# Seven-product scheme extended to the last feature pair of the first two FFN thirds, with new storage for its left-hand sums, a uniform down-projection order and two more early weight mixes

A Trainium2 kernel in Tile, reviewed for correctness before it was run.

## The reference

~~~python
import math
import jax, jax.numpy as jnp
from jax import lax
import numpy as np
D_MODEL = 2048
BATCH = 1
SEQ = 256
DEPTH = 1
MIX_WIDTH = D_MODEL
HEAD_DIM = 128
ATTN_WIDTH = MIX_WIDTH // 2
ATTN_HEADS = ATTN_WIDTH // HEAD_DIM
POOL_WIDTH = MIX_WIDTH - ATTN_WIDTH
POOL_WINDOWS = (2, 4, 8, 16)
POOL_GROUPS = len(POOL_WINDOWS)
POOL_GROUP_WIDTH = POOL_WIDTH // POOL_GROUPS
IN_WIDTH = 3 * ATTN_WIDTH + POOL_WIDTH
MOBA_BLOCK = 256
MOBA_TOPK = 3
Q_CHUNK = 64
REL_BUCKETS = 32
REL_MAX_DIST = 1024
D_FF = 256 * ((8 * D_MODEL // 3 + 255) // 256)
CONV_WIDTH = 3
EPS = 1e-6
NEG = -1e30
kernel_name = 'hybrid_moba_pool_convffn'
def rms_norm(x, g):
    xf = x.astype(jnp.float32)
    y = xf * lax.rsqrt(jnp.mean(xf * xf, axis=-1, keepdims=True) + EPS)
    return (y * g.astype(jnp.float32)).astype(x.dtype)
def rel_bucket(dist):
    n = jnp.maximum(dist, 0)
    max_exact = REL_BUCKETS // 2
    nf = jnp.maximum(n, max_exact).astype(jnp.float32)
    large = max_exact + (jnp.log(nf / max_exact) / math.log(REL_MAX_DIST / max_exact)
                         * (REL_BUCKETS - max_exact)).astype(jnp.int32)
    large = jnp.minimum(large, REL_BUCKETS - 1)
    return jnp.where(n < max_exact, n, large)
def moba_attention(q, k, v, rel_bias):
    B, H, S, Dh = q.shape
    nb = -(-S // MOBA_BLOCK)
    S_pad = nb * MOBA_BLOCK
    pad = ((0, 0), (0, 0), (0, S_pad - S), (0, 0))
    q, k, v = jnp.pad(q, pad), jnp.pad(k, pad), jnp.pad(v, pad)
    K = min(MOBA_TOPK, nb)
    kb = k.reshape(B, H, nb, MOBA_BLOCK, Dh)
    vb = v.reshape(B, H, nb, MOBA_BLOCK, Dh)
    k_mean = jnp.mean(kb.astype(jnp.float32), axis=3)
    gate = jnp.einsum('bhsd,bhnd->bhsn', q.astype(jnp.float32), k_mean)
    q_blk = jnp.arange(S_pad) // MOBA_BLOCK
    past = jnp.arange(nb)[None, :] < q_blk[:, None]
    gate = jnp.where(past, gate, NEG)
    _, sel = lax.top_k(gate, K)
    n_chunks = S_pad // Q_CHUNK
    sel_chunks = sel.reshape(B, H, n_chunks, Q_CHUNK, K).transpose(2, 0, 1, 3, 4)
    b_idx = jnp.arange(B)[:, None, None, None]
    h_idx = jnp.arange(H)[None, :, None, None]
    offs = jnp.arange(MOBA_BLOCK)
    scale = Dh ** -0.5
    def chunk(args):
        c, sel_c = args
        q0 = c * Q_CHUNK
        own = q0 // MOBA_BLOCK
        qc = lax.dynamic_slice_in_dim(q, q0, Q_CHUNK, axis=2)
        q_pos = q0 + jnp.arange(Q_CHUNK)
        k_sel = kb[b_idx, h_idx, sel_c]
        v_sel = vb[b_idx, h_idx, sel_c]
        s_sel = jnp.einsum('bhqd,bhqnkd->bhqnk', qc, k_sel).astype(jnp.float32) * scale
        kpos_sel = sel_c[..., None] * MOBA_BLOCK + offs
        bias_sel = rel_bias[h_idx[..., None], rel_bucket(q_pos[:, None, None] - kpos_sel)]
        valid = (sel_c < own)[..., None]
        s_sel = jnp.where(valid, s_sel + bias_sel.astype(jnp.float32), NEG)
        s_sel = s_sel.reshape(B, H, Q_CHUNK, K * MOBA_BLOCK)
        k_own = lax.dynamic_index_in_dim(kb, own, axis=2, keepdims=False)
        v_own = lax.dynamic_index_in_dim(vb, own, axis=2, keepdims=False)
        s_own = jnp.einsum('bhqd,bhkd->bhqk', qc, k_own).astype(jnp.float32) * scale
        dist_own = q_pos[:, None] - (own * MOBA_BLOCK + offs)[None, :]
        bias_own = rel_bias[:, rel_bucket(dist_own)].astype(jnp.float32)
        s_own = jnp.where(dist_own >= 0, s_own + bias_own, NEG)
        probs = jax.nn.softmax(jnp.concatenate([s_sel, s_own], axis=-1), axis=-1)
        p_sel = probs[..., :K * MOBA_BLOCK].reshape(
            B, H, Q_CHUNK, K, MOBA_BLOCK).astype(v.dtype)
        p_own = probs[..., K * MOBA_BLOCK:].astype(v.dtype)
        return (jnp.einsum('bhqnk,bhqnkd->bhqd', p_sel, v_sel)
                + jnp.einsum('bhqk,bhkd->bhqd', p_own, v_own))
    outs = lax.map(chunk, (jnp.arange(n_chunks), sel_chunks))
    out = outs.transpose(1, 0, 3, 2, 4).reshape(B, S_pad, H * Dh)
    return out[:, :S]
def multiscale_pool(p, pool_w, pool_scale):
    B, S, C = p.shape
    pf = p.astype(jnp.float32)
    csum = jnp.concatenate([jnp.zeros((B, 1, C), jnp.float32), jnp.cumsum(pf, axis=1)], axis=1)
    t = jnp.arange(S)
    outs = []
    for g, w in enumerate(POOL_WINDOWS):
        sl = slice(g * POOL_GROUP_WIDTH, (g + 1) * POOL_GROUP_WIDTH)
        cg = csum[:, :, sl]
        start = jnp.maximum(t + 1 - w, 0)
        count = jnp.minimum(t + 1, w).astype(jnp.float32)[None, :, None]
        mixed = (cg[:, 1:] - cg[:, start]) / count - pf[:, :, sl]
        outs.append(jnp.einsum('bsc,cd->bsd', mixed.astype(p.dtype), pool_w[g]))
    return jnp.concatenate(outs, axis=-1) * pool_scale
def conv_ffn(h, w_up, conv_w, conv_b, w_down):
    u = h @ w_up
    S = u.shape[1]
    u_pad = jnp.pad(u, ((0, 0), (CONV_WIDTH - 1, 0), (0, 0)))
    y = conv_b
    for i in range(CONV_WIDTH):
        y = y + conv_w[i] * u_pad[:, i:i + S]
    gate, val = jnp.split(y, 2, axis=-1)
    return (jax.nn.silu(gate) * val) @ w_down
def setup_inputs(seed: int = 0) -> dict:
    key = jax.random.key(seed)
    ks = jax.random.split(key, 16)
    f32 = jnp.float32
    nrm = lambda k, shape, s: jax.random.normal(k, shape, f32) * s
    return {
        'x': nrm(ks[0], (BATCH, SEQ, D_MODEL), 1.0),
        'attn_norm_g': 1.0 + nrm(ks[1], (DEPTH, D_MODEL), 0.02),
        'w_in': nrm(ks[2], (DEPTH, D_MODEL, IN_WIDTH), D_MODEL ** -0.5),
        'q_norm_g': 1.0 + nrm(ks[3], (DEPTH, HEAD_DIM), 0.02),
        'k_norm_g': 1.0 + nrm(ks[4], (DEPTH, HEAD_DIM), 0.02),
        'rel_bias': nrm(ks[5], (ATTN_HEADS, REL_BUCKETS), 0.5),
        'pool_w': nrm(ks[6], (DEPTH, POOL_GROUPS, POOL_GROUP_WIDTH, POOL_GROUP_WIDTH), POOL_GROUP_WIDTH ** -0.5),
        'pool_scale': 1.0 + nrm(ks[7], (DEPTH, POOL_WIDTH), 0.1),
        'w_out': nrm(ks[8], (DEPTH, MIX_WIDTH, D_MODEL), MIX_WIDTH ** -0.5),
        'ffn_norm_g': 1.0 + nrm(ks[9], (DEPTH, D_MODEL), 0.02),
        'w_up': nrm(ks[10], (DEPTH, D_MODEL, 2 * D_FF), D_MODEL ** -0.5),
        'conv_w': nrm(ks[11], (DEPTH, CONV_WIDTH, 2 * D_FF), CONV_WIDTH ** -0.5),
        'conv_b': nrm(ks[12], (DEPTH, 2 * D_FF), 0.01),
        'w_down': nrm(ks[13], (DEPTH, D_FF, D_MODEL), D_FF ** -0.5),
    }
def reference(x, attn_norm_g, w_in, q_norm_g, k_norm_g, rel_bias, pool_w, pool_scale,
              w_out, ffn_norm_g, w_up, conv_w, conv_b, w_down):
    B, S, _ = x.shape
    def heads(t):
        return t.reshape(B, S, ATTN_HEADS, HEAD_DIM).transpose(0, 2, 1, 3)
    for l in range(DEPTH):
        h = rms_norm(x, attn_norm_g[l])
        proj = h @ w_in[l]
        q, k, v, p = jnp.split(proj, [ATTN_WIDTH, 2 * ATTN_WIDTH, 3 * ATTN_WIDTH], axis=-1)
        q = rms_norm(heads(q), q_norm_g[l])
        k = rms_norm(heads(k), k_norm_g[l])
        a = moba_attention(q, k, heads(v), rel_bias)
        m = multiscale_pool(p, pool_w[l], pool_scale[l])
        x = x + jnp.concatenate([a, m], axis=-1) @ w_out[l]
        x = x + conv_ffn(rms_norm(x, ffn_norm_g[l]), w_up[l], conv_w[l], conv_b[l], w_down[l])
    return x
_drawn_inputs = setup_inputs
def setup_inputs(seed=0):
    import zlib
    import numpy as np
    out = dict(_drawn_inputs(seed))
    spreads = {}
    factors = {'attn_norm_g': 4.403, 'q_norm_g': 8.0, 'k_norm_g': 8.0, 'ffn_norm_g': 4.177, 'conv_b': 8.0}
    for name, (base, spread) in spreads.items():
        noise = np.random.default_rng([zlib.crc32(name.encode()), seed]).standard_normal(out[name].shape)
        drawn = base * np.exp(spread * noise) if base else spread * noise
        out[name] = __import__('jax').numpy.asarray(drawn.astype(out[name].dtype))
    for name, factor in factors.items():
        out[name] = (out[name] * factor).astype(out[name].dtype)
    return out
~~~

## The kernel before

This version passed the check below.

Parts that the change does not touch are left out, as marked.

~~~python
from contextlib import ExitStack
import numpy as np
import concourse.bass as bass
import concourse.tile as tile
from concourse import mybir
from concourse._compat import with_exitstack
F32 = mybir.dt.float32
F32R = mybir.dt.float32r
AF = mybir.ActivationFunctionType
OP = mybir.AluOpType
AX = mybir.AxisListType
P = 128
D = 2048
S = 256
NT = S // P
HD = 128
NH = 8
KT = D // P
DFF = 5632
NF = DFF // P
WINDOWS = (2, 4, 8, 16)
EPS = 1e-6
NEG = -1e30
L = 384
CH = 2048
HALF = CH // 2
AHEAD = 5
FROM = 36
AFTER_DOWN = (97, 145)
RAWS = 4
C_FFN, C_PS, C_QG, C_KG, C_CW, C_CB = 0, 16, 24, 25, 26, 26 + 3 * 2 * NF
NPAR = C_CB + 2 * NF
OK = (0, 4, 12, 8)
WOFF = ((32, 32), (16, 36))
THIRDS = ((0, 8), (8, 16), (16, 22))
SEVEN = 2 * (((1, 2, 3, 4, 5, 6), (1, 2, 3, 4, 5, 6, 7)),) + (((0, 1, 2, 3, 4), (0, 1, 2, 3)),)
EARLY = (37, 38, 40, 42, 44)
PLACES = ((2, 2.5, 3, 3.5, 4, 4.5, 5, 6, 6.5), (0, 0.5, 1, 1.5, 2, 2.5, 3, 4, 4.5, 5, 6, 6.5), (0, 0.5, 1, 1.5, 2, 2.5, 3, 3.5, 4))
def out_order(blocks, pools):
    a, b, *rest = blocks
    return [a[0], a[1], pools[0], b[0], pools[1], b[1], *a[2:], *b[2:]] + [h for c in rest for h in c]
def down_order(size, sevens, nb):
    return [*sevens, *(j for j in range(size) if j not in sevens)] if nb else list(range(size))
def plan():
    rows = [(k, i) for i, k in enumerate(24 * ["tok"] + 25 * ["feat"])]
    makes, t = list(EARLY), 0
    for (g0, g1), sevens, places in zip(THIRDS, SEVEN, PLACES):
        c = rows[-1][1] + 1
        makes += [len(rows) + 4 * int(p) + (5 if p % 1 else 2) for p in places]
        rows += [("feat", c + i) for i in range(4 * (g1 - g0))]
        c = rows[-1][1] + 1
        for nb in range(2):
            for i, j in enumerate(down_order(g1 - g0, sevens[nb], nb)):
                seven = j in sevens[nb]
                if seven:
                    rows.append(("sum", t))
                    t += 1
                rows.append(("rest" if seven else "tok", c + nb * (g1 - g0) + i))
    assert len(makes) == t, (len(makes), t)
    return rows, makes
def bucket(n):
    if n < 16:
# ... lines 63 to 68 left out
def layer(ctx: ExitStack, tc: tile.TileContext, xT, wts, mix, par, rel_d, ident_d, icnt_d, out):
    nc = tc.nc
    ctx.enter_context(tc.manual_schedule())
    keep = ctx.enter_context(tc.tile_pool(name="keep", bufs=1))
    wpool = ctx.enter_context(tc.tile_pool(name="wpool", bufs=3))
    mm = ctx.enter_context(tc.tile_pool(name="mm", bufs=2, space=bass.MemoryType.PSUM))
    sm = ctx.enter_context(tc.tile_pool(name="sm", bufs=2, space=bass.MemoryType.PSUM))
    dram = ctx.enter_context(tc.tile_pool(name="dram", bufs=1, space=bass.MemoryType.DRAM))
    ectx = ExitStack()
    early = ectx.enter_context(tc.tile_pool(name="early", bufs=1))
    def acc(name):
        return mm.tile([P, 2, 512], F32, name=name, tag="acc")
    def aux(name):
        return mm.tile([P, 512], F32, name=name, tag="aux", bufs=2)
    def small(name):
        return sm.tile([P, 512], F32, name=name, tag="small")
    pv = keep.tile([P, NPAR], F32, name="pv")
# ... lines 86 to 89 left out
    mixed = [dram.tile([P, CH], F32, name=f"mixed{i}", tag=f"mixed{i}") for i in range(len(makes))]
    order = [r for c in range(len(rows)) for r in [c] + [("make", i) for i, m in enumerate(makes) if m == c]][4:]
    def width(c):
        return 1536 if rows[c][0] == "rest" else CH
    late, free, place = {}, [f"raw{i}" for i in range(RAWS)], {}
    def raw_tile(c):
        tag = place[c] = free.pop(0)
        pool = wpool if tag != f"raw{RAWS}" else late["pool"]
        return pool.tile([P, CH], F32, name="raw", tag=tag, bufs=1)
    def load(c, lo=0, n=None, queue=None):
        if c not in raws:
            raws[c] = raw_tile(c)
        if isinstance(c, tuple):
            src, n = mix[c[1]], CH
        else:
# ... lines 105 to 108 left out
    def split_piece(c, lo, n):
        if c not in wparts:
            wparts[c] = high_tile(c), low_tile(c)
        wh, wl = (w[:, lo:lo + n] for w in wparts[c])
        w = raws[c][:, lo:lo + n]
        nc.scalar.activation(wh, w, AF.Copy)
        nc.vector.tensor_tensor(wl, w, wh.bitcast(F32), op=OP.subtract)
    def high_tile(c):
        o = WOFF[rows[c][0] == "feat"][0]
        return wpool.tile([P, CH + 64], F32R, name="wh", tag="wh", bufs=4)[:, o:o + CH]
    def low_tile(c):
        o = WOFF[rows[c][0] == "feat"][1]
        return wpool.tile([P, CH + 64], F32R, name="wl", tag="wl")[:, o:o + CH]
# ... lines 122 to 128 left out
    def high(c):
        wparts[c] = w, = (high_tile(c)[:, :width(c)],)
        nc.scalar.activation(w, raws[c][:, :width(c)], AF.Copy)
    def low(c):
        wh, = wparts[c]
        wl = low_tile(c)[:, :width(c)]
        nc.vector.tensor_tensor(wl, raws[c][:, :width(c)], wh.bitcast(F32), op=OP.subtract)
        wparts[c] = wh, wl
        release(c)
    def make(i):
# ... lines 139 to 143 left out
        nc.sync.dma_start(mixed[i], r)
        later(2, lambda: refill(("make", i)))
    def half(u):
        c, k = where[u]
        parts = wparts.pop(c) if k else wparts[c]
        return tuple(w[:, k * HALF:(k + 1) * HALF] for w in parts)
    def release(c):
        raws.pop(c)
        refill(c)
    def refill(c):
        free.append(place.pop(c))
        load_next()
    def load_next():
        if order:
            c = order.pop(0)
            if not isinstance(c, tuple) and c < KT // 2:
                load_xT(2 * c, 2 * c + 2)
            load(c)
    def val_half(u, ps):
        ks = (u,) if u < KT - 2 else (KT - 2, KT - 1)
        parts = [half(k) for k in ks] if u < KT - 1 else st.pop("val")
        if u == KT - 2:
            st["val"] = parts
        if u == 0:
            (wh, wl), = parts
            for lo, n in FIRST:
                b, ws = lo // 512, slice(lo, lo + n)
                for a, w in ((0, wh), (1, wh), (0, wl)):
                    for t in range(NT):
                        nc.tensor.matmul(ps[b][:, t, lo % 512:lo % 512 + n], xh[:, 0, a, t * P:(t + 1) * P], w[:, ws],
                                         start=(a == 0 and w is wh and lo % 512 == 0), stop=False,
                                         skip_group_check=True)
            return
        for b in (0, 1) if u < KT - 2 else (u - KT + 2,):
            for k, (wh, wl) in zip(ks, parts):
                for t in range(NT):
                    ws, ts = slice(b * 512, (b + 1) * 512), slice(t * P, (t + 1) * P)
                    for n, (a, w) in enumerate(((0, wh), (0, wl), (1, wh))):
                        nc.tensor.matmul(ps[b][:, t, :], xh[:, k, a, ts], w[:, ws], start=False,
                                         stop=(k == KT - 1 and n == 2), skip_group_check=True)
    def tok_half(u, act, k0, ps, first, last):
        wh, wl = half(u)
        for k in range(2):
            for t in range(NT):
                ws, ts = slice(k * 512, (k + 1) * 512), slice(t * P, (t + 1) * P)
                for n, (a, w) in enumerate(((0, wh), (0, wl), (1, wh))):
                    nc.tensor.matmul(ps[:, t, :], act[:, k0 + k, a, ts], w[:, ws],
                                     start=(first and k == 0 and n == 0),
# ... lines 192 to 214 left out
    xh = keep.tile([P, KT, 2, S], F32R, name="xh", tag="h")
    xboth = keep.tile([P, KT + 2 * KT * S], F32, name="xboth", tag="c")
    xin = xboth[:, KT:KT + KT * S].rearrange("p (k t) -> p k t", t=S)
    xsq = xboth[:, KT + KT * S:].rearrange("p (a n) -> p a n", a=4)
    ident = keep.tile([P, P], F32, name="ident")
    ones = keep.tile([P, P], F32, name="ones")
# ... lines 221 to 230 left out
    PAD = 16
    rel = early.tile([NH, 32], F32, name="rel")
    rsb = early.tile([NH, L], F32, name="rsb", tag="e", bufs=3)
    icnt = early.tile([P, 4, 16], F32, name="icnt")
    v = early.tile([P, NT, NH * HD], F32, name="v")
    pa = [early.tile([P, 2, PAD + S], F32, name=f"pa{i}") for i in range(3)]
# ... lines 237 to 246 left out
    FIRST = ((0, 256), (256, 256), (512, 512))
# ... lines 248 to 275 left out
    band = dram.tile([NH, 32, L], F32, name="band")
# ... lines 277 to 290 left out
    def bias_tile(h0, queue):
        t = early.tile([P, 4, S], F32, name="T", tag="T")
# ... lines 293 to 297 left out
    def rsqrt(dst, t, n, pool, tag):
        s, r = tag if isinstance(tag, tuple) else (pool.tile([P, n], F32, name="rs" + i, tag=tag + i)
# ... lines 300 to 307 left out
    def row_scale(dst, sq, pool):
        ps = small("ps_row")
        nc.tensor.matmul(ps[:, :S], ones, sq, start=True, stop=True)
        t = pool.tile([P, S], F32, name="trow", tag="trow")
# ... lines 312 to 315 left out
    qs = keep.tile([P, 1], F32, name="qs")
    e1 = keep.tile([P, NT], F32, name="e1")
    rrow = keep.tile([P, S], F32, name="rrow", tag="rrow")
# ... lines 319 to 322 left out
    def stats1():
        sq = xsq[:, 0, :S]
        t1 = early.tile([P, NT], F32, name="t1")
# ... lines 326 to 333 left out
    def raw_heads(ps, name):
        n = early.tile([P, NT * 4, HD], F32, name=name + "n", tag="hn", bufs=3)
        nc.scalar.activation(n, ps.rearrange("p t (h d) -> p (t h) d", d=HD), AF.Copy)
        return n
    def head_norm(n, name):
        sq = early.tile([P, NT * 4, HD], F32, name="sq", tag="sq")
        nc.scalar.activation(sq, n, AF.Square)
        m = early.tile([P, NT * 4], F32, name="m", tag="m")
# ... lines 342 to 345 left out
        r = early.tile([P, NT * 4], F32, name="hr", tag="hr")
# ... lines 347 to 349 left out
    def turn(src, name, n):
        x = early.tile([P, 4, n, 32], F32, name=name + "x", tag="hn" if n == 8 else "ex", bufs=3 if n == 8 else 2)
        nc.vector.transpose(x.rearrange("p j n b -> p n j b"), src.rearrange("p (n j b) -> p n j b", j=4, b=32))
        return x, dram.tile([P, 4 * n * 32], F32, name=name + "d", tag=name + "d")
# ... lines 354 to 362 left out
    def head_T(d, name, tag):
        dst = early.tile([P, 4, NT * 4, 32], F32, name=name, tag=tag, bufs=3 if tag == "hn" else 1)
        land(dst, d, NT * 4, nc.gpsimd if tag == "hn" else nc.sync)
        return dst
    def gains(b):
        q = early.tile([P, NT * 4, 4, 32], F32, name="qT", tag="qT")
# ... lines 369 to 371 left out
    HALVES = ((0, slice(0, P)), (1, slice(P, L)))
    def scores(h, qT, kT, T):
# ... lines 374 to 378 left out
        e = early.tile([P, L], F32, name="e", tag="e", bufs=3)
        mx = early.tile([P, 4], F32, name="mx", tag="mx", bufs=3)
# ... lines 381 to 397 left out
    def probs_T(h):
        d = hst[h]
        eT = early.tile([P, 4, 3, 32], F32, name="eT", tag="eT", bufs=3)
        land(eT, d, 3, nc.gpsimd)
        hst[h] = eT
    def head_out(h):
# ... lines 404 to 409 left out
        if "cat" not in st:
            st["cat"] = keep.tile([P, KT, 2, S], F32R, name="cat", tag="c")
# ... lines 412 to 419 left out
    def pool_window(ps, g):
        s = early.tile([P, 2, S], F32, name="pst", tag=("sq", "hn")[g % 2], bufs=(1, 3)[g % 2])
# ... lines 422 to 432 left out
    def window_mean(g):
# ... lines 434 to 436 left out
        nc.vector.tensor_tensor(cur[:, :, PAD:PAD + w], cur[:, :, PAD:PAD + w],
                                icnt[:, g:g + 1, :w].to_broadcast([P, 2, w]), op=OP.mult)
        nc.vector.scalar_tensor_tensor(s, cur[:, :, PAD:], 1.0 / w, pa[0][:, :, PAD:], op0=OP.mult, op1=OP.subtract)
    def pool_mixed(g):
        s = st.pop(("win", g))
        c = slice(8 + 2 * g, 10 + 2 * g)
        nc.scalar.activation(st["cat"][:, c, 0, :], s, AF.Copy)
        nc.vector.tensor_tensor(st["cat"][:, c, 1, :], s, st["cat"][:, c, 0, :].bitcast(F32), op=OP.subtract)
    def pool_half(u, g0):
        wh, wl = half(u)
        cat = st["cat"]
        for i in range(2):
            g = g0 - i
            ps = [(small if i else aux)("ps_pool")[:, :S] for m in range(2)]
            for m in range(2):
                feat_sum(ps[m], wh, wl, cat,
                         [(slice((2 * i + k) * 256 + m * P, (2 * i + k) * 256 + (m + 1) * P), 8 + 2 * g + k)
                          for k in range(2)], True, True)
            st["pool", i] = ps
        for i in range(2):
            g, ps = g0 - i, st.pop(("pool", i))
            parts = [(8 + 2 * g + m, ps[m], col(C_PS + 2 * g + m)) for m in range(2)]
            for k, src, gc in parts:
                nc.scalar.activation(cat[:, k, 0, :], src, AF.Copy, scale=gc)
            for k, src, gc in parts:
                nc.vector.scalar_tensor_tensor(cat[:, k, 1, :], src, gc, cat[:, k, 0, :].bitcast(F32),
                                               op0=OP.mult, op1=OP.subtract)
    steps, hooks, pre, deferred = [], [], {}, []
    hold, splits, now, agenda, firsts, pending = set(), [], [0], {}, {}, []
    where = []
    def later(n, f):
        agenda.setdefault(now[0] + n, []).append(f)
    def tok_block(post):
        box = {}
        for i in range(8):
            def run(u, i=i):
# ... lines 473 to 475 left out
                if i == 7:
                    post(box["ps"])
            steps.append([run])
    def feat_block(act, ks, post, final=False):
        box, runs = {}, []
        for i, k0 in enumerate(ks):
            def run(u, i=i, k0=k0):
                if i == 0:
# ... lines 484 to 486 left out
                if i == len(ks) - 1:
                    post(box["ps"] if final else box["acc"])
            runs.append([run])
        return runs
    def after(u, f):
        hooks.append((u, f))
    XK = (0, 4, 8, 12)
    box_v = []
    for k in range(KT):
        def run(u):
# ... lines 497 to 499 left out
            if u >= KT - 2:
                nm = "kq"[u - KT + 2]
                st[nm, 0] = raw_heads(box_v[u - KT + 2], nm + "0")
        steps.append([run])
    for nm in "kq":
        tok_block(lambda ps, nm=nm: st.__setitem__((nm, 1), raw_heads(ps, nm + "1")))
    for b in range(2):
        tok_block(lambda ps, b=b: v_evac(ps, b))
    for g in (3, 2, 1, 0):
# ... lines 509 to 514 left out
        else:
            after(e, lambda g=g: (window_sums(g, 1, 1), window_mean(g)))
            after(e + 1, lambda g=g: deferred.append(lambda: pool_mixed(g)))
    for u in range(AHEAD, 8):
        pre[u - AHEAD] = lambda u=u: x_split(u, u + 1)
# ... lines 520 to 530 left out
    after(17, bias_rows)
    after(23, lambda: st.__setitem__(("T", 0), bias_tile(0, nc.gpsimd)))
    for b in range(2):
        for nm, u0, u1 in (("k", (19, 26)[b], (23, 41)[b]), ("q", (22, 36)[b], (26, 39)[b])):
            after(u0, lambda nm=nm, b=b: (st.__setitem__((nm, b), head_norm(st[nm, b], f"{nm}{b}")),
                                          store(st[nm, b], nc.gpsimd)))
            after(u1, lambda nm=nm, b=b: st.__setitem__(
                (nm + "T", b), head_T(st[nm, b], nm + "T", "kT" if nm == "k" else "hn")))
        after((31, 47)[b], lambda b=b: gains(b))
        for j in range(4):
# ... lines 541 to 543 left out
            after(u, lambda h=h, b=b: scores(h, st["qT", b], st["kT", b], st["T", b]))
            after(u + 1, lambda h=h: (normalise(h), probs_turn(h), store(hst[h], nc.gpsimd)))
            after(ul, lambda h=h: probs_T(h))
        if b == 0:
            after(41, lambda: st.__setitem__(("T", 1), bias_tile(4, nc.sync)))
    def open_late():
        ectx.close()
        pool = ctx.enter_context(tc.tile_pool(name="late", bufs=1))
        late["pool"] = pool
        late["prow"] = pool.tile([P, 8], F32, name="prow", tag="prow")
        late["qrow"] = pool.tile([32, 3, 8], F32, name="qrow", tag="qrow")
        late["x2f"] = [block("x2f").rearrange("p (k t) -> p k t", t=S) for _ in range(4)]
        for k0, k1 in ((0, 2), (2, 4), (4, 8), (8, 12), (12, KT)):
            nc.sync.dma_start(x2_tiles(k0, k1), xT[:, KT + k0 * S:KT + k1 * S].rearrange("p (k t) -> p k t", t=S))
        late["sq"] = pool.tile([P, 2, S], F32, name="sq2", tag="y1")
        late["u"] = pool.tile([P, 2, 2 + S], F32, name="u")
        nc.gpsimd.memset(late["u"][:, :, :2], 0.0)
        free.append(f"raw{RAWS}")
        load_next()
    def x2_tiles(k0, k1):
        return late["x2f"][k0 // 4][:, k0 % 4:k0 % 4 + k1 - k0, :]
    def scratch(name):
        return late["pool"].tile([P, 2, S], F32, name=name, tag="fs", bufs=2)
    def block(name, dt=F32):
        return late["pool"].tile([P, 1024], dt, name=name, tag="sums", bufs=6)
    def residual(ps, g):
        x2, s = x2_tiles(2 * g, 2 * g + 2), scratch("fs")
        add_halves(s, ps)
        nc.vector.tensor_tensor(x2, s, x2, op=OP.add)
# ... lines 573 to 575 left out
        s = late["pool"].tile([P, 2, S], F32, name="xs", tag="y0")
        nc.scalar.activation(s, x2, AF.Square)
        nc.vector.tensor_tensor(late["sq"], late["sq"], s, op=OP.add)
    def x2_split(g):
        if "h" not in late:
            late["h"] = keep.tile([P, KT, 2, S], F32R, name="x2h", tag="h")
        x2, dst = x2_tiles(2 * g, 2 * g + 2), late["h"]
        for i in range(2):
            nc.scalar.activation(dst[:, 2 * g + i, 0, :], x2[:, i, :], AF.Copy, scale=col(C_FFN + 2 * g + i))
        for i in range(2):
            nc.vector.scalar_tensor_tensor(dst[:, 2 * g + i, 1, :], x2[:, i, :], col(C_FFN + 2 * g + i),
                                           dst[:, 2 * g + i, 0, :].bitcast(F32), op0=OP.mult, op1=OP.subtract)
    def x2_turn(q):
        if q == 0:
            late["x2"] = late["pool"].tile([P, NT, D], F32, name="x2")
        x = block("x2x").rearrange("p (n j b) -> p n j b", n=8, j=4)
        nc.vector.transpose(x.rearrange("p n j b -> p j n b"),
                            x2_tiles(4 * q, 4 * q + 4).rearrange("p j (n b) -> p j n b", b=32))
        d = dram.tile([P, 1024], F32, name="x2d", tag="x2d", bufs=2)
        nc.gpsimd.dma_start(d, x.rearrange("p n j b -> p (n j b)"))
        for i in range(4):
            for t in range(NT):
                dst = late["x2"][32 * i:32 * i + 32, t, q * 512:(q + 1) * 512]
                nc.gpsimd.dma_start(dst.rearrange("c (j f) -> c j f", j=4),
                                    bass.AP(tensor=d.tensor, offset=d.offset + t * 512 + i * 128,
                                            ap=[[1024, 32], [32 * 1024, 4], [1, 128]]))
    def sums2():
        sq, pool = late["sq"], late["pool"]
        x, r, q = sq[:, 1, :], late["prow"], late["qrow"]
        nc.vector.transpose(x, sq[:, 0, :])
# ... lines 606 to 611 left out
        d = dram.tile([32, 8], F32, name="row_d", tag="row_d")
        nc.gpsimd.dma_start(d, q[:, 0, :])
        late["row"] = pool.tile([P, 2, S], F32, name="row", tag="y0")[:, 0, :]
        nc.gpsimd.dma_start(late["row"], bass.AP(tensor=d.tensor, offset=d.offset, ap=[[0, P], [1, S]]))
    def stats2():
        late["rrow"] = keep.tile([P, S], F32, name="rrow2", tag="rrow")
        a, b = scratch("rs0"), scratch("rs1")
        t = a[:, 0, :]
        mean_sq(t.rearrange("p (j a) -> p a j", a=32), late["row"].rearrange("p (a j) -> p a j", j=8))
        rsqrt(late["rrow"], t, S, late["pool"], (a[:, 1, :], b[:, 0, :]))
    o0 = len(steps)
    outs = []
    for g in range(D // 256):
        def post(ps, g=g):
            residual(ps, g)
            if g == D // 256 - 1:
# ... lines 628 to 630 left out
                x2_split(g)
        outs.append(feat_block(lambda: st["cat"], OK, post))
    pools = [[lambda u, g=g: pool_half(u, g)] for g in (3, 1)]
    steps += out_order(outs, pools)
# ... lines 635 to 641 left out
    def conv(f0_, which, apart=None):
        u = late["u"]
        y = late["pool"].tile([P, 2, S], F32, name="y", tag=f"y{which}")
        z = [scratch("z") for _ in range(2)]
        def half_of(m):
# ... lines 647 to 649 left out
            for i in range(2):
                nc.scalar.activation(z[i][:, m, :], u[:, m, 1 - i:1 - i + S], AF.Copy, scale=cw[1 - i])
        half_of(0)
        later(apart, lambda: half_of(1)) if apart else half_of(1)
        return y, z
    def taps(y, z):
        for t in z:
            nc.vector.tensor_tensor(y, y, t, op=OP.add)
        return y
    def gate(ps, g):
        if g == 0:
            stats2()
        conv_in(ps)
        def rest(parts):
            y = late["gate"] = taps(*parts)
            pending.append(lambda: nc.scalar.activation(y, y, AF.Silu))
        def start():
            parts = conv(2 * g, 0)
            later(2, lambda: rest(parts))
        deferred.append(start)
    def value(ps, g, j, seven, end, at_once):
        conv_in(ps)
        def join(y):
            if j == 0:
                late["hid"] = keep.tile([P, KT, 2, S], F32R, name="hid", tag="c")
            hid, ks = late["hid"], slice(2 * j, 2 * j + 2)
            nc.vector.tensor_tensor(y, y, late["gate"], op=OP.mult)
            pending.append(lambda: nc.scalar.activation(hid[:, ks, 0, :], y, AF.Copy))
            if end:
                pending.pop()()
            later(1 if end and at_once else 2, lambda: rest2(y, hid, ks))
        def rest(parts):
            y = taps(*parts)
            if end:
                later(1 if at_once else 2, lambda: join(y))
            else:
                join(y)
        def start():
            if end and at_once:
                later(2, apart)
                return
            parts = conv(NF + 2 * g, 1)
            later(4 if end else 2, lambda: rest(parts))
        def apart():
            parts = conv(NF + 2 * g, 1, 2)
            later(4, lambda: rest(parts))
        deferred.append(start)
        def rest2(y, hid, ks):
            nc.vector.tensor_tensor(hid[:, ks, 1, :], y, hid[:, ks, 0, :].bitcast(F32), op=OP.subtract)
            if seven:
                f = lambda: late.__setitem__(("S", j), left_sums(y, end, at_once))
                later(16, f) if end else f()
    def left_sums(y, alone, at_once):
        s = y.rearrange("p a (b n) -> p (a b) n", n=P)
        parts = block("sums", F32R).rearrange("p (a b n) -> p a b n", a=2, n=P)
        for out_, a, b, op in ((3, 3, 1, OP.subtract), (1, 0, 1, OP.subtract), (0, 3, 0, OP.add), (2, 2, 0, OP.subtract)):
            nc.vector.tensor_tensor(s[:, out_, :], s[:, a, :], s[:, b, :], op=op)
        pending.append(lambda: nc.scalar.activation(parts[:, 0], s, AF.Copy))
        low_part = lambda: nc.vector.tensor_tensor(parts[:, 1], s, parts[:, 0].bitcast(F32), op=OP.subtract)
        if alone:
            pending.pop()()
            later(2, low_part)
        elif at_once:
            later(5, low_part)
        else:
            firsts.setdefault(now[0] + 4, []).append(low_part)
        return parts
    def product(ps, left, right, first, last):
        (ah, al), (wh, wl) = left, right
        for n, (a, w) in enumerate(((ah, wh), (ah, wl), (al, wh))):
            nc.tensor.matmul(ps, a, w, start=(first and n == 0), stop=(last and n == 2), skip_group_check=True)
    def quarters(c):
        return [tuple(w[:, i * 512:(i + 1) * 512] for w in wparts[c]) for i in range(wparts[c][0].shape[1] // 512)]
    def seven_mixed(u, j, run, first):
        c = where[u][0]
        t3, t1, t2, t4 = quarters(c)
        del wparts[c]
        s2, s3, _, s1 = (tuple(late["S", j][:, a, i, :] for a in range(2)) for i in range(4))
        a22 = tuple(late["hid"][:, 2 * j + 1, a, P:] for a in range(2))
        p1, p5, p6, p7 = run["p"]
        product(p6, s2, t2, first, False)
        product(p7, s3, t3, first, False)
        product(run["c"][1][0], a22, t4, (1, 0) in run["left"], False)
        product(p5, s1, t1, first, False)
    def seven_rest(u, j, run, first, last):
        c = where[u][0]
        b11, b22, b21 = quarters(c)
        del wparts[c]
        a11, a12 = (tuple(late["hid"][:, 2 * j + k, a, :P] for a in range(2)) for k in range(2))
        s4 = tuple(late["S", j][:, a, 2, :] for a in range(2))
        c0 = run["c"][0]
        product(run["p"][0], a11, b11, first, last)
        product(c0[0], a12, b21, (0, 0) in run["left"], False)
        product(c0[1], s4, b22, (0, 1) in run["left"], False)
        run["left"] &= {(1, 1)}
        if last:
            a = scratch("sa").rearrange("p a n -> p (a n)")
            nc.scalar.activation(a, run["p"][0], AF.Copy)
            deferred.append(lambda: seven_sums(run, a))
    def seven_sums(run, a):
        x2, c = late["x2"], run["x2"]
        _, p5, p6, p7 = run.pop("p")
        adds = [lambda: nc.vector.tensor_tensor(c(0, 0), a, c(0, 0), op=OP.add),
                lambda: nc.vector.tensor_tensor(c(0, 1), c(0, 1), b, op=OP.subtract),
                lambda: nc.vector.tensor_tensor(c(1, 0), d, c(1, 0), op=OP.add),
                lambda: nc.vector.tensor_tensor(c(1, 1), c(1, 1), d, op=OP.subtract)]
        if run["n"]:
            b = scratch("sb")
        else:
            b = late["pool"].tile([P, 2, S], F32, name="sb", tag="y0")
        b = b.rearrange("p a n -> p (a n)")
        nc.vector.tensor_tensor(b, a, p6, op=OP.subtract)
        if run["n"]:
            adds.pop(0)()
        d = scratch("sd").rearrange("p a n -> p (a n)")
        nc.vector.tensor_tensor(d, b, p7, op=OP.add)
        second = x2[:, :, run["n"] + 512:run["n"] + 1024]
        nc.vector.tensor_tensor(second, second, p5[:, None, :].to_broadcast([P, 2, 512]), op=OP.subtract)
        for i, f in enumerate(adds):
            f() if run["end"] else later((2 if run["n"] else 4) + 2 * min(i, 2), f)
    def eight_products(u, j, run, fresh, last, final):
        hid = late["hid"]
        parts = [half(u), half(u + 1)]
        for t in range(NT):
            for b in range(2):
                cuts, c = [(run["c"][t][b], 0, 512, (t, b) in fresh)], run["c"][t][b]
                if final and t and b:
                    cuts = [(c[:, :256], 0, 256, (t, b) in fresh), (run["spare"][:, :256], 256, 256, True)]
                for ps, lo, m, new in cuts:
                    w = slice(b * 512 + lo, b * 512 + lo + m)
                    for i, (wh, wl) in enumerate(parts):
                        act = tuple(hid[:, 2 * j + i, a, t * P:(t + 1) * P] for a in range(2))
                        product(ps, act, (wh[:, w], wl[:, w]), new and i == 0, last and i == 1)
                    if final and t and not lo:
                        run["done"](t, b * 512, 512)
                    if lo:
                        x2 = late["x2"][:, t, run["n"] + 768:run["n"] + 1024]
                        nc.vector.tensor_tensor(x2, ps, x2, op=OP.add)
                        nc.sync.dma_start(out[:, t, run["n"] + 768:run["n"] + 1024], x2)
            if last and not (final and t):
                run["done"](t, 0, 1024)
            while splits:
                splits.pop()()
    for n, ((g0, g1), sevens) in enumerate(zip(THIRDS, SEVEN)):
        ups = []
        for g in range(g0, g1):
            ups.append(feat_block(lambda: late["h"], XK, lambda ps, g=g: gate(ps, g)))
            ups.append(feat_block(lambda: late["h"], XK,
                                  lambda ps, g=g, j=g - g0, sevens=sevens, end=g == g1 - 1: value(ps, g, j, any(j in s for s in sevens), end, sevens[0][0] == 0 and g >= g1 - 2)))
        u0 = len(steps)
        steps += [h for b in ups for h in b]
        if n == 0:
            for q in range(4):
                after(u0 + 2 + 3 * q, lambda q=q: x2_turn(q))
        for nb in range(2):
            run = {"n": nb * 1024, "end": n == 2 and nb == 1}
            def done(t, lo, m, run=run, n=n, nb=nb):
                x2 = late["x2"][:, t, run["n"] + lo:run["n"] + lo + m]
                c = run["c"][t]
                if m == 1024:
                    parts = [(c[b], x2[:, b * 512:(b + 1) * 512]) for b in range(2)]
                else:
                    parts = [(c[lo // 512], x2)]
                for b, (ps, x) in enumerate(parts):
                    add = lambda ps=ps, x=x: nc.vector.tensor_tensor(x, ps, x, op=OP.add)
                    later(3, add) if not nb and t and b else add()
                if n == 2:
                    k = min(m, 768 - lo) if nb and t else m
                    store = lambda: nc.sync.dma_start(out[:, t, run["n"] + lo:run["n"] + lo + k], x2[:, :k])
                    store() if nb else later(9, store)
            run["done"] = done
            run["x2"] = lambda t, b, run=run: late["x2"][:, t, run["n"] + b * 512:run["n"] + (b + 1) * 512]
            fresh0 = {(t, b) for t in range(NT) for b in range(2)}
            js = down_order(g1 - g0, sevens[nb], nb)
            for j in js:
                def chunk(u, j=j, nb=nb, run=run, sevens=sevens[nb], js=js, fresh0=fresh0, end=n == 2 and nb == 1):
                    if j == js[0]:
                        run["left"] = set(fresh0)
                        pair = [acc("ps_down") for _ in range(2)]
                        ones_ = [[f("ps_down") for f in (aux, small)] for _ in range(2)]
                        twos = [[t[:, b, :] for b in range(2)] for t in pair]
                        if nb:
                            (p6, p7), (p5, p1), (c10, c00), (c01, c11) = twos + ones_
                            run["c"] = [[c00, c01], [c10, c11]]
# ... lines 834 to 836 left out
                        run["spare"] = twos[0][0]
                    if j in sevens:
                        seven_mixed(u, j, run, j == sevens[0])
                    else:
                        eight_products(u, j, run, run["left"], j == js[-1], end and j == js[-1])
                        run["left"] = set()
                if j == js[-1]:
                    hold.add(len(steps))
                steps.append([chunk])
                steps.append([lambda u, j=j, run=run, sevens=sevens[nb]: j in sevens and
                              seven_rest(u, j, run, j == sevens[0], j == sevens[-1])])
    for u, f in hooks:
        steps[u].append(f)
    n = len(steps)
    assert n == 2 * wts.shape[0], (n, wts.shape)
    starts = {}
    for c, (kind, i) in enumerate(rows):
        for k in range(1 if kind in ("sum", "rest") else 2):
            where.append((c, k))
        starts[len(where) - k - 1] = c
    assert n == len(where), (n, len(where))
    for u in range(n):
        if u in pre:
            pre[u]()
        if u + AHEAD < 8:
            split_half(u + AHEAD)
        elif u in starts:
            c, now[0] = starts[u] + 2, u
            for f in firsts.pop(u, ()):
# ... lines 866 to 870 left out
            if FROM <= c < len(rows):
                splits.append(lambda c=c: low(c))
                if u not in hold:
                    splits.pop()()
            for i, m in enumerate(makes):
                if m == c:
                    make(i)
# ... lines 878 to 886 left out
def chunks(w_in, pool_w, w_out, w_up, w_down):
# ... lines 888 to 890 left out
    mix = []
    def pair(w, k, c0, seven):
        b11, b12, b21, b22 = (w[(k + i) * P:(k + i + 1) * P, c0 + j * 512:c0 + (j + 1) * 512]
                              for i in range(2) for j in range(2))
        if seven:
            mix.append(np.concatenate([b22, b12, b11, b21], axis=1))
            return [np.concatenate([b11, b22], axis=1), np.concatenate([b21, np.zeros_like(b21)], axis=1)]
        return [np.concatenate([b11, b12], axis=1), np.concatenate([b21, b22], axis=1)]
    def feat(w, c0, ks):
        return [w[k * P:(k + 4) * P, c0:c0 + 256].reshape(4, P, 256).transpose(1, 0, 2).reshape(P, HALF) for k in ks]
    XK = (0, 4, 8, 12)
# ... lines 902 to 904 left out
    pw = feat(pool_w[::-1].reshape(4 * 256, 256), 0, (0, 4))
    for g in (3, 2, 1, 0):
        out += feat(w_in, 3072 + 256 * g, XK)
    out += out_order([feat(w_out, 256 * g, OK) for g in range(D // 256)], pw)
    w_down = turned(w_down)
    for (g0, g1), sevens in zip(THIRDS, SEVEN):
        for g in range(g0, g1):
            out += feat(w_up, 256 * g, XK) + feat(w_up, DFF + 256 * g, XK)
        for nb in range(2):
            for j in down_order(g1 - g0, sevens[nb], nb):
                out += pair(w_down, 2 * (g0 + j), 1024 * nb, j in sevens[nb])
    return np.stack([np.concatenate(out[i:i + 2], axis=1) for i in range(0, len(out), 2)]), np.stack(mix)
def kernel(x, attn_norm_g, w_in, q_norm_g, k_norm_g, rel_bias, pool_w, pool_scale,
           w_out, ffn_norm_g, w_up, conv_w, conv_b, w_down):
    import concourse.bacc as bacc
    from concourse.bass_utils import run_bass_kernel_spmd
    x, w_in, pool_w, w_out, w_up, w_down = (np.asarray(a)[0] for a in (x, w_in, pool_w, w_out, w_up, w_down))
    def cols(a):
        a = np.asarray(a)[0]
# ... lines 924 to 926 left out
    icnt = np.ones((P, 4, 16), np.float32)
    for g, w in enumerate(WINDOWS):
        icnt[:, g, :w] = np.float32(w) / (np.arange(w) + 1).astype(np.float32)
    wts, mix = chunks(w_in, pool_w, w_out, w_up, w_down)
# ... lines 931 to 941 left out
    args = [nc.dram_tensor(k, a.shape, mybir.dt.from_np(a.dtype), kind="ExternalInput").ap()
            for k, a in arrays.items()]
    out = nc.dram_tensor("out", (P, NT, D), F32, kind="ExternalOutput").ap()
# ... lines 945 to 949 left out
~~~

## The change

The change turns one more eight-product pair into a seven-product pair in the first column half of thirds 0 and 1, saving matmul time. Both column halves now run the seven-product pairs first and the plain pair last. The left sums of the last pair (j = 7) must therefore exist before step 12 of the down phase, so they move out of the shared `sums` ring into the idle `u` and `y0` buffers. Two further weight mixes are made early, at rows 16 and 27.

~~~diff
--- before.py
+++ after.py
@@ -32,16 +32,16 @@
 NPAR = C_CB + 2 * NF
 OK = (0, 4, 12, 8)
 WOFF = ((32, 32), (16, 36))
 THIRDS = ((0, 8), (8, 16), (16, 22))
-SEVEN = 2 * (((1, 2, 3, 4, 5, 6), (1, 2, 3, 4, 5, 6, 7)),) + (((0, 1, 2, 3, 4), (0, 1, 2, 3)),)
-EARLY = (37, 38, 40, 42, 44)
+SEVEN = 2 * (2 * ((1, 2, 3, 4, 5, 6, 7),),) + (((0, 1, 2, 3, 4), (0, 1, 2, 3)),)
+EARLY = (16, 27, 37, 38, 40, 42, 44)
 PLACES = ((2, 2.5, 3, 3.5, 4, 4.5, 5, 6, 6.5), (0, 0.5, 1, 1.5, 2, 2.5, 3, 4, 4.5, 5, 6, 6.5), (0, 0.5, 1, 1.5, 2, 2.5, 3, 3.5, 4))
 def out_order(blocks, pools):
     a, b, *rest = blocks
     return [a[0], a[1], pools[0], b[0], pools[1], b[1], *a[2:], *b[2:]] + [h for c in rest for h in c]
-def down_order(size, sevens, nb):
-    return [*sevens, *(j for j in range(size) if j not in sevens)] if nb else list(range(size))
+def down_order(size, sevens):
+    return [*sevens, *(j for j in range(size) if j not in sevens)]
 def plan():
     rows = [(k, i) for i, k in enumerate(24 * ["tok"] + 25 * ["feat"])]
     makes, t = list(EARLY), 0
     for (g0, g1), sevens, places in zip(THIRDS, SEVEN, PLACES):
@@ -49,9 +49,9 @@
         makes += [len(rows) + 4 * int(p) + (5 if p % 1 else 2) for p in places]
         rows += [("feat", c + i) for i in range(4 * (g1 - g0))]
         c = rows[-1][1] + 1
         for nb in range(2):
-            for i, j in enumerate(down_order(g1 - g0, sevens[nb], nb)):
+            for i, j in enumerate(down_order(g1 - g0, sevens[nb])):
                 seven = j in sevens[nb]
                 if seven:
                     rows.append(("sum", t))
                     t += 1
@@ -555,12 +555,14 @@
         late["x2f"] = [block("x2f").rearrange("p (k t) -> p k t", t=S) for _ in range(4)]
         for k0, k1 in ((0, 2), (2, 4), (4, 8), (8, 12), (12, KT)):
             nc.sync.dma_start(x2_tiles(k0, k1), xT[:, KT + k0 * S:KT + k1 * S].rearrange("p (k t) -> p k t", t=S))
         late["sq"] = pool.tile([P, 2, S], F32, name="sq2", tag="y1")
-        late["u"] = pool.tile([P, 2, 2 + S], F32, name="u")
-        nc.gpsimd.memset(late["u"][:, :, :2], 0.0)
+        new_u()
         free.append(f"raw{RAWS}")
         load_next()
+    def new_u():
+        late["u"] = late["pool"].tile([P, 2, 2 + S], F32, name="u", tag="u")
+        nc.gpsimd.memset(late["u"][:, :, :2], 0.0)
     def x2_tiles(k0, k1):
         return late["x2f"][k0 // 4][:, k0 % 4:k0 % 4 + k1 - k0, :]
     def scratch(name):
         return late["pool"].tile([P, 2, S], F32, name=name, tag="fs", bufs=2)
@@ -658,8 +660,10 @@
         return y
     def gate(ps, g):
         if g == 0:
             stats2()
+        elif any(g == g0 for g0, _ in THIRDS):
+            new_u()
         conv_in(ps)
         def rest(parts):
             y = late["gate"] = taps(*parts)
             pending.append(lambda: nc.scalar.activation(y, y, AF.Silu))
@@ -697,24 +701,28 @@
         def rest2(y, hid, ks):
             nc.vector.tensor_tensor(hid[:, ks, 1, :], y, hid[:, ks, 0, :].bitcast(F32), op=OP.subtract)
             if seven:
                 f = lambda: late.__setitem__(("S", j), left_sums(y, end, at_once))
-                later(16, f) if end else f()
+                later(1, f) if end else f()
     def left_sums(y, alone, at_once):
         s = y.rearrange("p a (b n) -> p (a b) n", n=P)
-        parts = block("sums", F32R).rearrange("p (a b n) -> p a b n", a=2, n=P)
+        if alone:
+            pair = [late["pool"].tile([P, n], F32R, name="sums7", tag=tag)[:, :512] for n, tag in ((516, "u"), (512, "y0"))]
+        else:
+            pair = list(block("sums", F32R).rearrange("p (a n) -> p a n", a=2)[:, a, :] for a in range(2))
+        pair = [t.rearrange("p (b n) -> p b n", n=P) for t in pair]
         for out_, a, b, op in ((3, 3, 1, OP.subtract), (1, 0, 1, OP.subtract), (0, 3, 0, OP.add), (2, 2, 0, OP.subtract)):
             nc.vector.tensor_tensor(s[:, out_, :], s[:, a, :], s[:, b, :], op=op)
-        pending.append(lambda: nc.scalar.activation(parts[:, 0], s, AF.Copy))
-        low_part = lambda: nc.vector.tensor_tensor(parts[:, 1], s, parts[:, 0].bitcast(F32), op=OP.subtract)
+        pending.append(lambda: nc.scalar.activation(pair[0], s, AF.Copy))
+        low_part = lambda: nc.vector.tensor_tensor(pair[1], s, pair[0].bitcast(F32), op=OP.subtract)
         if alone:
             pending.pop()()
             later(2, low_part)
         elif at_once:
             later(5, low_part)
         else:
             firsts.setdefault(now[0] + 4, []).append(low_part)
-        return parts
+        return pair
     def product(ps, left, right, first, last):
         (ah, al), (wh, wl) = left, right
         for n, (a, w) in enumerate(((ah, wh), (ah, wl), (al, wh))):
             nc.tensor.matmul(ps, a, w, start=(first and n == 0), stop=(last and n == 2), skip_group_check=True)
@@ -723,9 +731,9 @@
     def seven_mixed(u, j, run, first):
         c = where[u][0]
         t3, t1, t2, t4 = quarters(c)
         del wparts[c]
-        s2, s3, _, s1 = (tuple(late["S", j][:, a, i, :] for a in range(2)) for i in range(4))
+        s2, s3, _, s1 = (tuple(t[:, i, :] for t in late["S", j]) for i in range(4))
         a22 = tuple(late["hid"][:, 2 * j + 1, a, P:] for a in range(2))
         p1, p5, p6, p7 = run["p"]
         product(p6, s2, t2, first, False)
         product(p7, s3, t3, first, False)
@@ -735,9 +743,9 @@
         c = where[u][0]
         b11, b22, b21 = quarters(c)
         del wparts[c]
         a11, a12 = (tuple(late["hid"][:, 2 * j + k, a, :P] for a in range(2)) for k in range(2))
-        s4 = tuple(late["S", j][:, a, 2, :] for a in range(2))
+        s4 = tuple(t[:, 2, :] for t in late["S", j])
         c0 = run["c"][0]
         product(run["p"][0], a11, b11, first, last)
         product(c0[0], a12, b21, (0, 0) in run["left"], False)
         product(c0[1], s4, b22, (0, 1) in run["left"], False)
@@ -755,9 +763,9 @@
                 lambda: nc.vector.tensor_tensor(c(1, 1), c(1, 1), d, op=OP.subtract)]
         if run["n"]:
             b = scratch("sb")
         else:
-            b = late["pool"].tile([P, 2, S], F32, name="sb", tag="y0")
+            b = late["pool"].tile([P, 2, S], F32, name="sb", tag="y1")
         b = b.rearrange("p a n -> p (a n)")
         nc.vector.tensor_tensor(b, a, p6, op=OP.subtract)
         if run["n"]:
             adds.pop(0)()
@@ -794,9 +802,9 @@
         ups = []
         for g in range(g0, g1):
             ups.append(feat_block(lambda: late["h"], XK, lambda ps, g=g: gate(ps, g)))
             ups.append(feat_block(lambda: late["h"], XK,
-                                  lambda ps, g=g, j=g - g0, sevens=sevens, end=g == g1 - 1: value(ps, g, j, any(j in s for s in sevens), end, sevens[0][0] == 0 and g >= g1 - 2)))
+                                  lambda ps, g=g, j=g - g0, sevens=sevens, end=g == g1 - 1: value(ps, g, j, any(j in s for s in sevens), end, g >= g1 - 2)))
         u0 = len(steps)
         steps += [h for b in ups for h in b]
         if n == 0:
             for q in range(4):
@@ -819,9 +827,9 @@
                     store() if nb else later(9, store)
             run["done"] = done
             run["x2"] = lambda t, b, run=run: late["x2"][:, t, run["n"] + b * 512:run["n"] + (b + 1) * 512]
             fresh0 = {(t, b) for t in range(NT) for b in range(2)}
-            js = down_order(g1 - g0, sevens[nb], nb)
+            js = down_order(g1 - g0, sevens[nb])
             for j in js:
                 def chunk(u, j=j, nb=nb, run=run, sevens=sevens[nb], js=js, fresh0=fresh0, end=n == 2 and nb == 1):
                     if j == js[0]:
                         run["left"] = set(fresh0)
@@ -910,9 +918,9 @@
     for (g0, g1), sevens in zip(THIRDS, SEVEN):
         for g in range(g0, g1):
             out += feat(w_up, 256 * g, XK) + feat(w_up, DFF + 256 * g, XK)
         for nb in range(2):
-            for j in down_order(g1 - g0, sevens[nb], nb):
+            for j in down_order(g1 - g0, sevens[nb]):
                 out += pair(w_down, 2 * (g0 + j), 1024 * nb, j in sevens[nb])
     return np.stack([np.concatenate(out[i:i + 2], axis=1) for i in range(0, len(out), 2)]), np.stack(mix)
 def kernel(x, attn_norm_g, w_in, q_norm_g, k_norm_g, rel_bias, pool_w, pool_scale,
            w_out, ffn_norm_g, w_up, conv_w, conv_b, w_down):
~~~

## The check

The check is the build for the chip, then a run in the instruction-level simulator with its race detector on. The run must end, and the outputs must be finite and agree with the reference within bounds. The ways it can end:

A. it passes
B. a data race: two accesses to the same memory (SBUF, PSUM or DRAM) that nothing orders, a PSUM bank conflict among them
C. a semaphore race: a wait that different increments can meet, or an increment or clear that is not ordered with a wait and can change what the wait sees
D. deadlock or hang: instructions wait on each other for ever, whether the build finds the cycle, the simulator stops, or the run times out
E. NaN or inf turns up in an output or on the way
F. wrong values: finite, but they differ from the reference by more than the check allows
G. a read of memory that was never written or still holds another tile's data, or an access out of bounds
H. the build refuses the kernel: no space, an operand or instruction that the hardware rules do not allow, or a check of the builder such as low-precision accumulation
I. the chip stops the program with an error

## The review, before the run

Below, U is the first down step of a third.

**Mix bookkeeping.** The sevens now total 7+7+7+7+5+4 = 37, and the makes total 7+9+12+9 = 37, so the assert in `plan` holds. `plan`, `chunks` and the step builder all use the same two-argument `down_order`, so the `mix` order matches the `("sum", t)` rows. The last of the first 16 makes is at row 78, and third 0's 14 sums are read from row 81 on. A make at row 16 finds its raw tile loaded: it is queued right after row 16, about three releases ahead. `wts` keeps its length, so `AFTER_DOWN`, which matches the wts indices after each down phase, still fits.

**Timing of the last pair.** With `at_once` true:
- `apart` runs at U+2 and the second conv half at U+4.
- The taps run at U+6, `join` at U+7 and `rest2` at U+8.
- `left_sums` runs at U+9 and its low part at U+11.
- The first read is `seven_mixed` for j = 7 at U+12.

**Tag `u`.** The last conv reads are at U+4 and the new high part is written at U+9. Its last read is in the second half, at about U+29. `new_u()` then runs in the next third's first `gate`, after U+32, and zeroes the two pad columns again. Sizes agree (516 elements).

**Tag `y0`.** The gate's last read is in `join` at U+7 and the low part is written at U+11. Moving `sb` of the first half to `y1` is needed. `y1` is free by then, since `low_part` at U+11 is its last reader and `seven_sums` runs after U+13.

**PSUM.** Starting the first half with sevens is what third 2 and every second half already do, with the same `run["left"]` handling. The banks and start flags are unchanged.

**Tag `sums`, the least trusted place.** `block` allocates from a ring: `tag="sums", bufs=6`. The old code called it once per pair and sliced both parts from one 1024-wide tile. The new branch is:

`pair = list(block("sums", F32R).rearrange("p (a n) -> p a n", a=2)[:, a, :] for a in range(2))`

Only `range(2)` is evaluated once in a generator expression. The element expression, `block(...)` included, is evaluated for each `a`. Each call to `left_sums` with `alone` false therefore creates two `sums` tiles: the high part goes in the first half of one, the low part in the second half of the other. Half of each tile is wasted.

Count the live tiles in third 0. Pairs j = 1..6 use this branch, so they need 12 tiles against 6 slots. None can be released early, because each `late["S", j]` is read in both column halves and S[1] is read last at about U+17. Even after the `x2f` and `x2x` blocks are gone, S[1], S[2] and S[3] fill all six slots.

S[4]'s first write, `nc.scalar.activation(pair[0], s, AF.Copy)`, comes during the up phase. It needs a slot that comes free only after the second-half products of j = 1. Those products come after the first-half products of j = 4 on TensorE, which read S[4]. They also need later `hid` parts that ScalarE writes behind the blocked activation. The wait is circular. Third 2 would fail alike, with 5 pairs needing 10 tiles.

Under the manual schedule nothing can reorder its way out, so the slot allocator should report the cycle during the build. Had `block` been called once, six pairs would have fitted six slots exactly, which is evidently the plan behind moving j = 7 elsewhere.

**Numerics.** The formulas are unchanged. One more pair in seven-product form adds little error.

Chances: A 3%, B 1%, C 1%, D 89%, E 0%, F 1%, G 2%, H 3%, I 0%.

Forecast: D

## The result

The version deadlocked.

~~~text
DeadlockException: Deadlock detected!
Tile sums_3697 (needed by I-3787, InstActivation from kernel.py::715) is waiting for a slot of tag 'sums' (without tag= or offset=, a tile's tag is its name) of pool 'late' (bufs=6); all of that tag's slots are held by sums_3073, sums_3074, sums_3281, sums_3282, sums_3489, sums_3490.
Tile raw_3796 (needed by I-3797, InstDMACopy from kernel.py::108) is waiting for a slot of tag 'raw4' of pool 'late' (bufs=1); all of that tag's slots are held by raw_3598.
If the tiles on a line above must be live at the same time, raise bufs= for their tag or give some of them another tag.
  line 953, in kernel: with tile.TileContext(nc) as tc:
~~~

## The repair

A later version passed the same check. Against the failing version:

~~~diff
--- before.py
+++ after.py
@@ -702,19 +702,20 @@
             nc.vector.tensor_tensor(hid[:, ks, 1, :], y, hid[:, ks, 0, :].bitcast(F32), op=OP.subtract)
             if seven:
                 f = lambda: late.__setitem__(("S", j), left_sums(y, end, at_once))
                 later(1, f) if end else f()
     def left_sums(y, alone, at_once):
         s = y.rearrange("p a (b n) -> p (a b) n", n=P)
         if alone:
             pair = [late["pool"].tile([P, n], F32R, name="sums7", tag=tag)[:, :512] for n, tag in ((516, "u"), (512, "y0"))]
         else:
-            pair = list(block("sums", F32R).rearrange("p (a n) -> p a n", a=2)[:, a, :] for a in range(2))
+            parts = block("sums", F32R)
+            pair = [parts[:, :512], parts[:, 512:]]
         pair = [t.rearrange("p (b n) -> p b n", n=P) for t in pair]
         for out_, a, b, op in ((3, 3, 1, OP.subtract), (1, 0, 1, OP.subtract), (0, 3, 0, OP.add), (2, 2, 0, OP.subtract)):
             nc.vector.tensor_tensor(s[:, out_, :], s[:, a, :], s[:, b, :], op=op)
         pending.append(lambda: nc.scalar.activation(pair[0], s, AF.Copy))
         low_part = lambda: nc.vector.tensor_tensor(pair[1], s, pair[0].bitcast(F32), op=OP.subtract)
         if alone:
             pending.pop()()
             later(2, low_part)
         elif at_once:
~~~

## Why

The fault is one line of the new branch in `left_sums`:

`pair = list(block("sums", F32R).rearrange("p (a n) -> p a n", a=2)[:, a, :] for a in range(2))`

In a generator expression only the outermost iterable, here `range(2)`, is evaluated once. The element expression is evaluated again for each `a`. `block` allocates on every call: `return late["pool"].tile([P, 1024], dt, name=name, tag="sums", bufs=6)`. Each call of `left_sums` with `alone` false therefore makes two 1024-wide tiles and uses half of each. The version before made one tile per call, with `parts = block("sums", F32R)...`.

The tool's numbers show this. The six holders come as consecutive pairs: 3073 and 3074, 3281 and 3282, 3489 and 3490. The pairs are 208 apart, and the waiter, 3697, is 208 after 3489. Three calls fill the six slots and the fourth finds none.

The first four such calls are those of pairs j = 1, 2, 3 and 4 of the first third, because `SEVEN` there is now `(1, 2, 3, 4, 5, 6, 7)` twice. None of their tiles can have been released by then, since each of them is still to be read in the down phase.

Line 715, by the repair's hunk numbering, is `pending.append(lambda: nc.scalar.activation(pair[0], s, AF.Copy))`. That is the first write of the fourth call's first tile.

In code order the holders are written first. The waiter, I-3787, comes next, still in the up phase. The holders' last reads come after both.
- S[1] is read in both column halves, last by `s4` in `seven_rest` of the second half. That is step 17 of the down phase counted from 0, after 8 pairs of two steps.
- TensorE reaches that step only after `seven_mixed` for j = 4 in the first half, which reads S[4], the tile the waiter is to write.
- The down phase also needs later `hid` parts, which ScalarE writes behind I-3787.

The waiter needs a slot, the slot needs those reads, and those reads need the waiter.

The `raw4` line of the message is most likely a consequence. `raw_3796` comes after I-3787 in number and waits for `raw_3598`. Weight chunks are read by ScalarE copies such as those in `high`, and these queue behind the blocked activation. Which reader of `raw_3598` is stuck is not settled, since part of that code is left out.

The repair replaces the line with `parts = block("sums", F32R)` and `pair = [parts[:, :512], parts[:, 512:]]`. The single call is the cure. Pairs j = 1 to 6 now need six tiles for six slots, and j = 7 uses tags `u` and `y0`. The demand is met rather than a check silenced, and the version passed. Writing the halves as slices instead of a `rearrange` gives the same layout and plays no part.

The new `u` and `y0` storage, `new_u`, the move of `sb` to `y1`, `EARLY` and `down_order` stand unchanged in the version that passed, so none of them is by itself the cause of the deadlock.

Raising `bufs` to 12 would also meet the count for all three thirds. Whether that much SBUF is free is not run.

## On a chip

No program reached the simulator, let alone a chip, because the deadlock was found while the kernel was built, at `with tile.TileContext(nc) as tc:`. If the same waits were carried into a program, the engines could not get past them, and "Debugging Trainium Hangs" in the Trainium skill lists an unsatisfiable set of dependencies among the causes of kernel hangs; no run shown goes that far.

## The review in hindsight

The review was right in both letter and cause. The step that decided it was reading what the generator expression evaluates on each pass: "The element expression, `block(...)` included, is evaluated for each `a`." From there it counted tiles against `bufs=6`, found that S[1], S[2] and S[3] fill all six slots, and placed the wait at the first write of S[4]. The message shows that picture: three pairs of consecutive tile numbers hold the tag, and an activation at the `pending.append` line waits.

It also followed the lifetime to its end. It placed the last read of S[1] at about U+17, behind the first-half products of j = 4 on TensorE, and so showed a circle rather than a mere shortage.

The passing repair agrees with its remark that a single `block` call would have fitted six pairs into six slots. Its findings on the `u`, `y0` and `y1` buffers, the early mixes and the new order are likewise consistent with that version, which keeps them all. The review did not mention the blocked `raw4` load, but nothing in the forecast depended on it.

## What to carry to other kernels

When a helper that allocates a tile moves into a comprehension or generator expression, check which part is evaluated once and which on every pass; an allocator in the element expression makes a new tile each time. Then count the tiles of that tag that must be live together against `bufs`, up to the last reader of the first one. A shortage becomes a deadlock when the reads that would free a slot depend, through data or through an engine's order, on the waiting write. In the tool message, consecutive tile numbers among the holders can be a sign of two allocations where one was meant.
